# A change to a kernel

A Trainium2 kernel in raw Bass. Each change is traced through the code before it is run; then its result is given, and at the end why.

## The inputs

From the reference program:

~~~python
D_MODEL = 1024
BATCH = 1
SEQ = 128
DEPTH = 2
DEC_BATCH = 1
DEC_SEQ = 256
PAST_LEN = 128
GRID_W = 64
N_MIXERS = 2
N_RWKV_LAYERS = (DEPTH + 1) // 2
N_NA_LAYERS = DEPTH // 2
HEAD_DIM = 64
N_HEADS = D_MODEL // HEAD_DIM
DECAY_LORA = 64
ICLR_LORA = 64
GATE_LORA = 128
WIN_ROWS = 8
WIN_COLS = 16
N_GROUPS = 4
EXPERTS_PER_GROUP = 4
N_EXPERTS = N_GROUPS * EXPERTS_PER_GROUP
TOP_K_IN_GROUP = 2
D_EXPERT = 256
N_MOD = 6
NORM_EPS = 1e-6
GN_EPS = 64e-5
ATTN_BLOCK = 128
kernel_name = 'bidir_rwkv7_natten_hmoe_step'
~~~

The reference program's inputs, by name, type and shape:

~~~text
x_prompt: float32 [1, 128, 1024]
x_sample: float32 [1, 256, 1024]
c: float32 [1, 1024]
state_rwkv: float32 [1, 1, 2, 16, 64, 64]
cache_na_k: float32 [1, 1, 128, 16, 64]
cache_na_v: float32 [1, 1, 128, 16, 64]
c_ctx: float32 [1024]
norm_mix: float32 [2, 1024]
norm_ffn: float32 [2, 1024]
ada_w: float32 [2, 1024, 6144]
ada_b: float32 [2, 6144]
rwkv_mu: float32 [1, 6, 1024]
rwkv_w_r: float32 [1, 1024, 1024]
rwkv_w_k: float32 [1, 1024, 1024]
rwkv_w_v: float32 [1, 1024, 1024]
rwkv_w_o: float32 [1, 1024, 1024]
rwkv_w0: float32 [1, 2, 1024]
rwkv_w1: float32 [1, 2, 1024, 64]
rwkv_w2: float32 [1, 2, 64, 1024]
rwkv_a0: float32 [1, 2, 1024]
rwkv_a1: float32 [1, 2, 1024, 64]
rwkv_a2: float32 [1, 2, 64, 1024]
rwkv_g1: float32 [1, 1024, 128]
rwkv_g2: float32 [1, 128, 1024]
rwkv_k_k: float32 [1, 1024]
rwkv_k_a: float32 [1, 1024]
rwkv_r_k: float32 [1, 16, 64]
rwkv_lnx_g: float32 [1, 1024]
rwkv_lnx_b: float32 [1, 1024]
na_w_qkv: float32 [1, 1024, 3072]
na_w_o: float32 [1, 1024, 1024]
na_rpb: float32 [1, 16, 15, 31]
moe_w_grp: float32 [2, 1024, 4]
moe_b_grp: float32 [2, 4]
moe_w_exp: float32 [2, 1024, 16]
moe_b_exp: float32 [2, 16]
moe_w1: float32 [2, 16, 1024, 256]
moe_w3: float32 [2, 16, 1024, 256]
moe_w2: float32 [2, 16, 256, 1024]
final_norm: float32 [1024]
~~~

## The kernel

This version passes the check below. Parts that the changes do not touch are left out, as marked.

~~~python
from contextlib import ExitStack
import numpy as np
import concourse.bass as bass
from concourse import mybir
F32 = mybir.dt.float32
BF16 = mybir.dt.bfloat16
I32 = mybir.dt.int32
ALU = mybir.AluOpType
ACT = mybir.ActivationFunctionType
AX = mybir.AxisListType
P = 128
D = 1024
DC = D // P
# ... lines 14 to 16 left out
H, HD = 16, 64
NS = 6
PIECE = 2048
# ... lines 20 to 29 left out
LEVELS = (4, 5)
# ... lines 31 to 39 left out
S_Y, S_PF, S_PB, S_AF, S_AB, S_R, S_K, S_V, S_NKK = range(9)
NSLAB = 9
def constants():
    s = np.arange(P)
    same = (s[:, None] // HD) == (s[None, :] // HD)
    out = {
        "c_ident": np.eye(P),
        "c_mean": np.full((P, P), 1.0 / D),
        "c_block": same * 1.0,
    }
    hs = np.zeros((P, DC, H))
    for c in range(DC):
        for p in range(P):
            hs[p, c, 2 * c + p // HD] = 1.0
    out["c_headsum"] = hs.reshape(P, DC * H)
    out["c_headcast"] = np.ascontiguousarray(hs.transpose(2, 1, 0)).reshape(H, DC * P)
    reset = np.ones((P, NT, P + 1))
    reset[:, :, 0] = 0.0
    out["c_reset"] = reset.reshape(P, NT * (P + 1))
    earlier = s[:, None] < s[None, :]
    causal = np.zeros((P, 2, 2, P))
    causal[:, 0, 0], causal[:, 0, 1] = earlier, earlier | np.eye(P, dtype=bool)
    causal[:, 1, 0], causal[:, 1, 1] = earlier.T, earlier.T | np.eye(P, dtype=bool)
    out["c_causal"] = causal.reshape(P, 4 * P)
    level = np.zeros((P, 2, len(LEVELS), HD))
    for i, l in enumerate(LEVELS):
        m = 1 << l
        for d in range(2):
            early = [n for n in range(P) if (n // m) % 2 == d]
            for j, n in enumerate(early):
                for t in range(P):
                    level[t, d, i, j] = float(t // (2 * m) == n // (2 * m) and (t // m) % 2 != d)
    out["c_level"] = level.reshape(P, 2 * len(LEVELS) * HD)
    out["c_lower"] = np.tile(np.tril(np.ones((16, 16)), -1).reshape(1, 256), (P, 1))
    col = np.arange(GRID)
    start = np.clip(col - WIN_C // 2, 0, GRID - WIN_C)[:, None]
    cap = np.where((col[None] >= start) & (col[None] < start + WIN_C), 3e38, -BIG)
    out["c_cap"] = np.concatenate([cap[::-1], cap[::-1]])
    sel = np.zeros((P, 4))
    for g in range(4):
        sel[32 * g + np.arange(4), np.arange(4)] = 1.0
    out["c_sel"] = sel
    fold = np.zeros((P, NG + NE))
    for g in range(4):
        fold[32 * g + np.arange(NG + NE), np.arange(NG + NE)] = 1.0
    out["c_fold"] = fold
    out["c_order"] = np.tile(np.arange(EPG, 0, -1.0), (P, NT)).reshape(P, NT * EPG)
    out["c_count"] = np.concatenate([np.tile(s, (P, 1)), s[:, None] + P * np.arange(2 * NT) + 1,
                                     np.tile(BT * np.arange(1.0, THRESHOLDS + 1), (P, 1)),
                                     np.tile([float(b) for pair in PAIR for b in pair] + [-1.0], (P, 1))], 1)
    return {k: np.ascontiguousarray(v, dtype=np.float32) for k, v in out.items()}
class Kernel:
    def __init__(self, nc, a, ctx):
        self.nc, self.a, self.ctx = nc, a, ctx
        self.taken = 0
        self.arrival = []
        self.used = {}
        self.plan = []
        sb = self.sb
        self.slab = sb("slab", [P, NSLAB, SLAB])
        self.ring = sb("ring", [P, NS, PIECE])
        self.ws = sb("ws", [P, 2 * 4864])
        self.ident = sb("ident", [P, P])
        self.mean = sb("mean", [P, P])
        self.vec = sb("vec", [P, NV])
        self.mod = sb("mod", [P, 96, 2])
        self.silu_c = sb("silu_c", [P, DC, 34])
        self.sel = sb("sel", [P, 4])
        self.eps = sb("eps", [P, 1])
        self.omka = sb("omka", [P, DC])
        self.sgate = sb("sgate", [P, T])
        self.s0t = sb("s0t", [P, 2, DC, HD])
        self.ep0 = sb("ep0", [P, 2, DC, NT])
        self.epe = sb("epe", [P, 2, DC, NT])
        self.headsum = sb("headsum", [P, DC, H])
        self.causal = sb("causal", [P, 2, 2, P], BF16)
        self.level = sb("level", [P, 2, len(LEVELS), HD], BF16)
        self.lower = sb("lower", [P, 256])
        self.ones16 = self.slab[:, S_NKK, 0:88].bitcast(BF16)
        spare = self.slab[:, S_K:S_NKK + 1, DC * T:SLAB].bitcast(I32)
        self.overflow_rows = spare[:, 0, 0:OVER]
        self.block_tokens = spare[:, 1, 0:PAIRS]
        self.block_rows = spare[:, 2, 0:PAIRS]
# ... lines 123 to 128 stand in the diff
    def sb(self, name, shape, dt=F32):
        return self.ctx.enter_context(self.nc.sbuf_tensor(name, shape, dt))
    def sem(self, name):
        self.phase_sems.append(self.nc.alloc_semaphore(name=name))
        return self.phase_sems[-1]
    def block(self):
        def run(body):
            with self.nc.Block() as block:
                body(block)
            self.nc.clear_and_free_semaphores(self.phase_sems)
            self.nc.all_engine_barrier()
            self.phase_sems = []
        return run
    def act3(self, s):
        return self.slab[:, s, 0:DC * T].rearrange("p (c t) -> p c t", c=DC)
    def tok3(self, s):
        return self.slab[:, s, 0:NT * D].rearrange("p (n d) -> p n d", n=NT)
    def p4(self, s):
        return self.slab[:, s, :].rearrange("p (c n t) -> p c n t", c=DC, n=NT)
def cols(w, j):
    return w[:, j * 256:(j + 1) * 256].rearrange("(c p) n -> p c n", p=P)
def add_pieces(k):
    a = k.a
    def whole(src, parts=DC):
        return lambda slot: [(k.ring[:, slot, :].rearrange("p (c n) -> p c n", c=parts), src)]
    def lora_in(slot):
        w = k.ring[:, slot, :].rearrange("p (g c n) -> p g c n", g=2, c=DC)
        return ([(w[:, 0, :, 64 * d:64 * d + 64], a["rwkv_w1"][0, d].rearrange("(c p) n -> p c n", p=P))
                 for d in range(2)]
                + [(w[:, 1, :, 64 * d:64 * d + 64], a["rwkv_a1"][0, d].rearrange("(c p) n -> p c n", p=P))
                   for d in range(2)])
    def gate_in(slot):
        w = k.ring[:, slot, 0:D].rearrange("p (c n) -> p c n", c=DC)
        return [(w, a["rwkv_g1"][0].rearrange("(c p) n -> p c n", p=P))]
    def lora_out(slot):
        return [(k.ring[:, slot, 0:D], a["rwkv_w2"][0].rearrange("d r n -> (d r) n")),
                (k.ring[:, slot, D:2 * D], a["rwkv_a2"][0].rearrange("d r n -> (d r) n"))]
    def gate_out(slot):
# ... lines 167 to 173 stand in the diff
    plan += [lora_out] + [None] * NS + [gate_out] + [whole(cols(a["rwkv_w_o"][0], j)) for j in range(4)] + [None] * 8
    def block_piece(name, layer, b):
        def piece(slot):
            return [(k.ring[:, slot, :], a[name][layer][b].rearrange("(p c) n -> p (c n)", p=P))]
        return piece
    def experts(layer):
        return [block_piece(n, layer, b) for s, pair in enumerate(PAIR) if s != SIDE
                for n in ("moe_w1", "moe_w3", "moe_w2") for b in pair if b < NE]
    plan += experts(0)
    plan += [whole(cols(a["na_w_qkv"][0], j)) for j in range(12)]
    plan += [whole(cols(a["na_w_o"][0], j)) for j in range(4)] + [None] * 2 + experts(1)
    k.plan = plan
    raised = [0] * NS
    for n, piece in enumerate(plan):
        raised[n % NS] += 16 * len(piece(n % NS)) if piece else 0
        k.arrival.append(raised[n % NS])
def load_piece(k, eng, n, first=0):
    if n >= len(k.plan) or k.plan[n] is None:
        return
    slot, before = n % NS, n - NS
    while before >= first and k.plan[before] is None and before not in k.used:
        before -= NS
    if before >= first and before in k.used:
        sem, value = k.used[before]
        eng.wait_ge(sem, value)
    for dst, src in k.plan[n](slot):
        eng.dma_start(dst, src).then_inc(k.ring_in[slot], 16)
def load_side(k, eng, layer, pieces):
    for i in pieces:
        name, e = (("moe_w1", "moe_w3", "moe_w2")[i // 2], PAIR[SIDE][i % 2])
        eng.dma_start(k.side[i], k.a[name][layer][e].rearrange("(p c) n -> p (c n)", p=P)).then_inc(k.side_in, 16)
def take_piece(k, eng, n):
    eng.wait_ge(k.ring_in[n % NS], k.arrival[n])
    return k.ring[:, n % NS, :]
def prefetch(k, eng, first, last):
    for n in range(first + NS, last + NS):
        load_piece(k, eng, n, first)
def piece_cols(w):
    return w.rearrange("p (c n) -> p c n", c=DC)
def load_tokens(k, eng, dst, sem):
    eng.dma_start(dst[:, 0, :], k.a["x_prompt"][0]).then_inc(sem, 16)
    eng.dma_start(dst[:, 1:NT, :], k.a["x_sample"][0].rearrange("(n p) d -> p n d", p=P)).then_inc(sem, 16)
def phase_inputs(k):
    nc, a = k.nc, k.a
    consts_in, vec_in, x_in = k.sem("consts_in"), k.sem("vec_in"), k.sem("x_in")
# ... lines 219 to 225 stand in the diff
    pieces = NS
    rvecs = [("norm_mix", 0, 16), ("norm_ffn", 16, 16), ("final_norm", 32, 8), ("c", 40, 8), ("c_ctx", 48, 8),
             ("rwkv_mu", 56, 48), ("rwkv_k_k", 104, 8), ("rwkv_k_a", 112, 8), ("rwkv_r_k", 120, 8)]
    @k.block()
    def _(block):
        @block.sync
        def _(sp):
            sp.dma_start(k.ident[:], a["c_ident"]).then_inc(consts_in, 16)
            for n, at, m in rvecs[0:5]:
# ... lines 235 to 240 stand in the diff
            for n, at, m in rvecs[5:]:
                act.dma_start(rows[0][at:at + m, :], flat(a[n])).then_inc(vec_in, 16)
            for n, at, m in (("rwkv_w0", 0, 16), ("rwkv_a0", 16, 16), ("rwkv_lnx_g", 32, 8), ("rwkv_lnx_b", 40, 8)):
# ... lines 244 to 254 stand in the diff
            nc.scalar.activation(k.silu_c[:, :, 3:4], c2[:, :, 0:1], ACT.Silu).then_inc(sig_c, 1)
            act.wait_ge(x_t, 4)
            nc.scalar.copy(x3[:, 4:8, :], k.psum[:, 4:8, 0:T]).then_inc(x_half, 1)
        @block.gpsimd
        def _(pool):
# ... lines 260 to 268 stand in the diff
            pe.wait_ge(vec_in, 16 * 14)
            at = 0
            for r in rows:
                n = r.shape[0]
# ... lines 273 to 278 stand in the diff
                    pe.wait_ge(vec_ok, 1)
                for n in range(NT):
                    last = nc.tensor.transpose(k.psum[:, c, n * P:(n + 1) * P], xt[:, n, c * P:(c + 1) * P], k.ident[:])
                last.then_inc(x_t, 1)
        @block.vector
        def _(dve):
            dve.wait_ge(vec_t, 1)
            nc.vector.tensor_copy(k.vec[:], vp).then_inc(vec_ok, 1)
            dve.wait_ge(vec_ok, 1)
            nc.vector.tensor_scalar(k.omka[:], k.vec[:, V_KA:V_KA + 8], -1.0, 1.0, ALU.mult, ALU.add).then_inc(x_half, 1)
            dve.wait_ge(x_t, 8)
            nc.vector.tensor_copy(x3[:, 0:4, :], k.psum[:, 0:4, 0:T]).then_inc(x_half, 1)
def flat(ap):
    names = "abcdef"[:len(ap.shape)]
    s = " ".join(names)
    if len(ap.shape) > 1:
        ap = ap.rearrange(f"{s} -> ({s})")
    return ap.rearrange("(r q) -> r q", q=P)
class Norm:
    ACT_PART, POOL_PART, DVE_PART = (0, 2, 4, 6), (1, 3, 5), (7,)
    SQ = 5000
    def __init__(self, k, name, x_slab, h_slab, tmp_slab, v_gain, mod_at, banks):
        self.k, self.mod_at = k, mod_at
        names = ("squared", "added", "summed", "rooted", "inverted", "spread", "scaled", "gained", "moved")
        (self.squared, self.added, self.summed, self.rooted, self.inverted, self.spread, self.scaled, self.gained, self.moved) = (
            k.sem(f"{name}_{n}") for n in names)
        self.x, self.h, self.tmp = k.act3(x_slab), k.act3(h_slab), k.act3(tmp_slab)
        self.gain = k.vec[:, v_gain:v_gain + DC]
        self.ms, self.rstd = k.psum[:, banks[0], 0:NT], k.psum[:, banks[1], 0:T]
        at = self.SQ
        self.total, self.sq = k.ws[:, at:at + T], [k.ws[:, at + T * (i + 1):at + T * (i + 2)] for i in range(2)]
        at += 3 * T
        self.root, self.inverse = k.ws[:, at:at + NT], k.ws[:, at + 4:at + 4 + NT]
        self.warm = k.ws[:, at + 8:at + 9]
        self.gs = k.ws[:, at + 16:at + 32].rearrange("p (c s) -> p c s", s=2)
    def square(self, act, c):
        dst = self.total if c == 0 else self.sq[c % 2]
        if c >= 3:
            act.wait_ge(self.added, c - 2)
        self.k.nc.scalar.activation(dst, self.x[:, c, :], ACT.Square).then_inc(self.squared, 1)
    def add(self, dve, c):
        dve.wait_ge(self.squared, c + 1)
        if c > 1:
            dve.wait_ge(self.added, c - 1)
        self.k.nc.vector.tensor_tensor(self.total, self.total, self.sq[c % 2], ALU.add).then_inc(self.added, 1)
    def mean_of_total(self, pe, sums=DC - 1):
        pe.wait_ge(self.added, sums)
        for n in range(NT):
            last = self.k.nc.tensor.matmul(self.ms[:, n:n + 1], self.total[:, P * n:P * n + P], self.k.mean[:, 0:1],
                                           start=True, stop=True)
        last.then_inc(self.summed, 1)
    def mean_of(self, c, squares):
        for n in range(NT):
            last = self.k.nc.tensor.matmul(self.ms[:, n:n + 1], squares[:, P * n:P * n + P], self.k.mean[:, 0:1],
                                           start=c == 0 and n == 0, stop=c == DC - 1 and n == NT - 1)
        last.then_inc(self.summed, 1)
    def warm_root(self):
        self.k.nc.scalar.activation(self.warm, self.k.eps[:], ACT.Sqrt).then_inc(self.moved, 1)
    def take_root(self, act, sums):
        act.wait_ge(self.summed, sums)
        self.k.nc.scalar.activation(self.root, self.ms, ACT.Sqrt, bias=self.k.eps[:]).then_inc(self.rooted, 1)
    def invert(self, dve):
        dve.wait_ge(self.rooted, 1)
        self.k.nc.vector.reciprocal(self.inverse, self.root).then_inc(self.inverted, 1)
    def broadcast(self, pe):
        pe.wait_ge(self.inverted, 1)
        for n in range(NT):
            last = self.k.nc.tensor.matmul(self.rstd[:, P * n:P * n + P], self.inverse[:, n:n + 1].to_broadcast([P, P]), self.k.ident[:],
                                           start=True, stop=True)
        last.then_inc(self.spread, 1)
    def scale(self, dve):
        dve.wait_ge(self.spread, 1)
        for c in range(DC):
            self.k.nc.vector.tensor_tensor(self.tmp[:, c, :], self.x[:, c, :], self.rstd, ALU.mult).then_inc(self.scaled, 1)
    def gains(self):
        at = self.mod_at + DC
        self.k.nc.vector.scalar_tensor_tensor(self.gs, self.k.mod[:, at:at + DC, :], 1.0,
                                              self.gain.unsqueeze(2).to_broadcast([P, DC, 2]), ALU.add, ALU.mult).then_inc(self.gained, 1)
    def shift_act(self, act, part):
        act.wait_ge(self.gained, 1)
        for c in part:
            act.wait_ge(self.scaled, c + 1)
            for s, (t0, t1) in enumerate(((0, CTX), (CTX, T))):
                self.k.nc.scalar.activation(self.h[:, c, t0:t1], self.tmp[:, c, t0:t1], ACT.Identity,
                                            bias=self.k.mod[:, self.mod_at + c, s:s + 1], scale=self.gs[:, c, s:s + 1]).then_inc(self.moved, 1)
    def shift_on(self, eng, ops, part):
        eng.wait_ge(self.gained, 1)
        for c in part:
            eng.wait_ge(self.scaled, c + 1)
            for s, (t0, t1) in enumerate(((0, CTX), (CTX, T))):
                ops.tensor_scalar(self.h[:, c, t0:t1], self.tmp[:, c, t0:t1], self.gs[:, c, s:s + 1],
                                  self.k.mod[:, self.mod_at + c, s:s + 1], ALU.mult, ALU.add).then_inc(self.moved, 1)
    def scale_final(self, dve):
        dve.wait_ge(self.spread, 1)
        for c in range(DC):
            self.k.nc.vector.scalar_tensor_tensor(self.h[:, c, :], self.x[:, c, :], self.gain[:, c:c + 1], self.rstd,
                                                  ALU.mult, ALU.mult).then_inc(self.scaled, 1)
# ... lines 376 to 382 stand in the diff
    norm = Norm(k, "mix0", S_Y, S_PF, S_NKK, V_NMIX, 0, (2, 3))
    squares = k.act3(S_AF)
    @k.block()
    def _(block):
# ... lines 387 to 398 stand in the diff
                    norm.broadcast(pe)
            pe.wait_ge(copied, 1)
            for t in range(4):
                last = nc.tensor.transpose(k.psum[:, 1, P * t:P * t + P], rows[:, P * t:P * t + P], k.ident[:])
# ... lines 403 to 409 stand in the diff
            for g in range(4):
                nc.scalar.activation(squares[:, 2 * g:2 * g + 2, :], norm.x[:, 2 * g:2 * g + 2, :], ACT.Square).then_inc(norm.squared, 1)
            norm.take_root(act, 1)
            act.wait_ge(multiplied, DC)
            nc.scalar.copy(rows, k.psum[:, 0, :]).then_inc(copied, 1)
            norm.shift_act(act, (0, 1, 2))
        @block.gpsimd
        def _(pool):
            norm.shift_on(pool, nc.gpsimd, (3, 4))
        @block.vector
        def _(dve):
            for i, m in enumerate((4, 2)):
                dve.wait_ge(norm.squared, 4) if i == 0 else dve.wait_ge(norm.added, 1)
                nc.vector.tensor_tensor(squares[:, 0:m, :], squares[:, 0:m, :], squares[:, m:2 * m, :], ALU.add).then_inc(norm.added, 1)
            dve.wait_ge(norm.added, 2)
            nc.vector.tensor_tensor(norm.total, squares[:, 0, :], squares[:, 1, :], ALU.add).then_inc(norm.added, 1)
            norm.invert(dve)
            norm.scale(dve)
            dve.wait_ge(turned, 1)
            bias = k.vec[:, V_ADAB:V_ADAB + 16].rearrange("p (g t) -> p g t", g=4)
            nc.vector.tensor_tensor(k.mod[:, 0:16, :].rearrange("p (g t) s -> p g t s", g=4), acc,
                                    bias.unsqueeze(3).to_broadcast([P, 4, 4, 2]), ALU.add).then_inc(added, 1)
            dve.wait_ge(added, 1)
            norm.gains()
            norm.shift_on(dve, nc.vector, (5, 6, 7))
def phase_rwkv_project(k):
    nc = k.nc
    first = k.taken
    k.taken += 14
    mixed = k.sem("mixed")
    proj, read_out = k.sem("proj"), k.sem("proj_read")
    step = k.sem("shift_step")
    h, dx = k.act3(S_PF), k.act3(S_PB)
    mix = [k.act3(S_AF), k.act3(S_AB)]
# ... lines 444 to 449 stand in the diff
    @k.block()
    def _(block):
        @block.vector
        def _(dve):
            n = 0
            for t0, t1_ in ((0, CTX), (CTX, T)):
                nc.vector.tensor_tensor(dx[:, :, t0 + 1:t1_ - 1], h[:, :, t0:t1_ - 2], h[:, :, t0 + 2:t1_], ALU.add).then_inc(step, 1)
                nc.vector.tensor_copy(dx[:, :, t0:t0 + 1], h[:, :, t0 + 1:t0 + 2]).then_inc(step, 1)
                nc.vector.tensor_copy(dx[:, :, t1_ - 1:t1_], h[:, :, t1_ - 2:t1_ - 1]).then_inc(step, 1)
            dve.wait_ge(step, 6)
            for g in range(2):
                nc.vector.scalar_tensor_tensor(dx[:, 4 * g:4 * g + 4, :], dx[:, 4 * g:4 * g + 4, :], 0.5,
                                               h[:, 4 * g:4 * g + 4, :], ALU.mult, ALU.subtract).then_inc(step, 1)
            dve.wait_ge(step, 8)
            for i, mu in enumerate(MIX_ORDER):
                if i >= 2:
                    dve.wait_ge(proj, i - 1 if i < 5 else 11)
                for c in range(DC):
                    nc.vector.scalar_tensor_tensor(mix[i % 2][:, c, :], dx[:, c, :], k.vec[:, V_MU + 8 * mu + c:V_MU + 8 * mu + c + 1],
                                                   h[:, c, :], ALU.mult, ALU.add).then_inc(mixed, 1)
        @block.tensor
        def _(pe):
            for i in range(3):
                if i != 1:
                    piece = take_piece(k, pe, first + i // 2)
                w = piece_cols(piece[:, D * (i % 2):D * (i % 2) + D])
                for c in range(DC):
                    pe.wait_ge(mixed, 8 * i + c + 1)
                    last = nc.tensor.matmul(bank(i)[:, 0:T], w[:, c, :], mix[i % 2][:, c, :], start=c == 0, stop=c == DC - 1)
                last.then_inc(proj, 1)
            k.used[first], k.used[first + 1] = (proj, 2), (proj, 3)
            o = 3
            for i in range(3, 5):
                for j in range(4):
                    n = first + 2 + 4 * (i - 3) + j
                    w = piece_cols(take_piece(k, pe, n))
                    for m in range(2):
                        if o >= 8:
                            pe.wait_ge(read_out, o - 7)
                        for c in range(DC):
                            if j == 0 and m == 0:
                                pe.wait_ge(mixed, 8 * i + c + 1)
                            last = nc.tensor.matmul(bank(o)[:, 0:T], w[:, c, m * P:(m + 1) * P], mix[i % 2][:, c, :],
                                                    start=c == 0, stop=c == DC - 1)
                        last.then_inc(proj, 1)
                        o += 1
                    k.used[n] = (proj, o)
            for j in range(4):
                w = piece_cols(take_piece(k, pe, first + 10 + j))
                for n in range(NT):
                    pe.wait_ge(read_out, o - 7)
                    for c in range(DC):
                        if j == 0 and n == 0:
                            pe.wait_ge(mixed, 40 + c + 1)
                        last = nc.tensor.matmul(bank(o)[:, 0:256], mix[1][:, c, n * P:(n + 1) * P], w[:, c, :],
                                                start=c == 0, stop=c == DC - 1)
                    last.then_inc(proj, 1)
                    o += 1
                k.used[first + 10 + j] = (proj, o)
        @block.sync
        def _(sp):
            for n in range(first + NS - 2, first + NS):
                load_piece(k, sp, n, n)
            prefetch(k, sp, first, first + 14)
# ... lines 514 to 521 stand in the diff
            for d in range(2):
                for i in range(2):
                    act.dma_start(k.a["inverses"][d, i].rearrange("(u n) -> u n", u=4)[:, 0:P * P].rearrange("u (s t) -> s u t", t=P),
                                  zeros.rearrange("p (u t) -> p u t", u=4)).then_inc(zero_out, 16)
            act.wait_ge(proj, 1)
            nc.scalar.activation(t1, bank(0)[:, 0:T], ACT.Tanh).then_inc(read_out, 1)
            act.wait_ge(proj, 2)
            nc.scalar.copy(t2, bank(1)[:, 0:T]).then_inc(read_out, 1)
            act.wait_ge(proj, 3)
            nc.scalar.activation(k.sgate[:], bank(2)[:, 0:T], ACT.Sigmoid).then_inc(read_out, 1)
            o = 3
            for dst in (r3, k3):
                for c in range(DC):
                    act.wait_ge(proj, o + 1)
                    nc.scalar.copy(dst[:, c, :], bank(o)[:, 0:T]).then_inc(read_out, 1)
                    o += 1
            for j in range(4):
                for n in range(NT):
                    act.wait_ge(proj, o + 1)
# ... lines 541 to 546 stand in the diff
    k.taken += 1
    names = ("z_done", "z_read", "consts2_in", "scanned", "kk_scaled", "kk_squared", "kk_summed", "kk_copied", "kk_rooted",
             "kk_floored", "kk_inverse", "cast_done", "nkk_ok", "state_in", "state_turned", "state_ok", "edges_ok", "mid_ok",
             "centred", "edge_zero")
    (z_done, z_read, consts2, scanned, kk_scaled, kk_squared, kk_summed, kk_copied, kk_rooted, kk_floored, kk_inverse,
     cast_done, nkk_ok, state_in, state_turned, state_ok, edges_ok, mid_ok, centred, edge_zero) = (k.sem(n) for n in names)
    t1, t2 = k.ws[:, 0:T], k.ws[:, T:2 * T]
    reset = k.ws[:, 768:768 + NT * (P + 1)]
    cast = k.ws[0:H, 1160:1160 + D].rearrange("h (c p) -> h c p", c=DC)
    norm2, norm, inverse = (k.ws[0:H, 2200 + T * i:2200 + T * i + T] for i in range(3))
    mid = [k.ws[:, 3356 + 24 * d:3356 + 24 * d + 24] for d in range(2)]
    state = k.ws[0:HD, 3410:3410 + 2 * D]
    k3, kk, sq = k.act3(S_K), k.act3(S_NKK), k.act3(S_AF)
    rates = k.p4(S_Y)
    def z_bank(d, c):
        return k.psum[:, 3 * d + c % 3, 0:T]
    @k.block()
    def _(block):
        @block.tensor
        def _(pe):
            w = take_piece(k, pe, first)
            def outer(i, src):
                for d in range(2):
                    rows = slice(HD * d, HD * d + HD)
                    for c in range(DC):
                        o = 16 * i + 8 * d + c
                        if c >= 3:
                            pe.wait_ge(z_read, o - 2)
                        elif i:
                            pe.wait_ge(z_read, 8 * (2 * i + d - 1))
                        nc.tensor.matmul(z_bank(d, c), w[rows, D * i + c * P:D * i + c * P + P], src[rows, :],
                                         start=True, stop=True).then_inc(z_done, 1)
            outer(0, t1)
            pe.wait_ge(consts2, 32)
            for c in range(DC):
                pe.wait_ge(kk_squared, c + 1)
                last = nc.tensor.matmul(k.psum[0:H, 6, 0:T], k.headsum[:, c, :], sq[:, c, :], start=c == 0, stop=c == DC - 1)
            last.then_inc(kk_summed, 1)
            outer(1, t2)
            k.used[first] = (z_done, 32)
            pe.wait_ge(z_read, 32)
            pe.wait_ge(state_in, 16)
            for d in range(2):
                for c in range(DC):
                    last = nc.tensor.transpose(k.psum[:, d, HD * c:HD * c + HD], state[:, D * d + c * P:D * d + c * P + P],
                                               k.ident[0:HD, 0:HD])
            last.then_inc(state_turned, 1)
            pe.wait_ge(kk_inverse, 1)
            for c in range(DC):
                if c >= 4:
                    pe.wait_ge(nkk_ok, c - 3)
                nc.tensor.matmul(k.psum[:, 2 + c % 4, 0:T], cast[:, c, :], inverse, start=True, stop=True).then_inc(cast_done, 1)
        @block.sync
        def _(sp):
            sp.dma_start(reset, k.a["c_reset"]).then_inc(consts2, 16)
            sp.dma_start(k.ws[0:H, 1160:1160 + D], k.a["c_headcast"]).then_inc(consts2, 16)
            sp.dma_start(state.rearrange("i (e h j) -> i e h j", e=2, h=H),
                         k.a["state_rwkv"][0, 0].rearrange("e h i j -> i e h j")).then_inc(state_in, 16)
            for i in range(4):
                load_ada(k, sp, i)
            prefetch(k, sp, first, first + 1)
        @block.scalar
        def _(act):
            act.wait_ge(edge_zero, 1)
            for d in range(2):
                if d == 1:
                    act.wait_ge(scanned, 8)
                for c in range(DC):
                    act.wait_ge(z_done, 8 * d + c + 1)
                    nc.scalar.activation(rates[:, c, :, 1:P + 1], z_bank(d, c).rearrange("p (n t) -> p n t", n=NT),
                                         ACT.Sigmoid, bias=k.vec[:, V_W0 + 8 * d + c:V_W0 + 8 * d + c + 1]).then_inc(z_read, 1)
            for c in range(DC):
                act.wait_ge(kk_scaled, c + 1)
                nc.scalar.activation(sq[:, c, :], kk[:, c, :], ACT.Square).then_inc(kk_squared, 1)
            act.wait_ge(kk_summed, 1)
            for d in range(2):
                dst = k.act3((S_AF, S_AB)[d])
                for c in range(DC):
                    act.wait_ge(z_done, 16 + 8 * d + c + 1)
                    nc.scalar.activation(dst[:, c, :], z_bank(d, c), ACT.Sigmoid,
# ... lines 627 to 635 left out
        def _(dve):
# ... lines 637 to 640 left out
            for d in range(2):
                p = k.slab[:, (S_PF, S_PB)[d], :].rearrange("p (c t) -> p c t", c=DC)
                src = k.slab[:, S_Y, :].rearrange("p (c t) -> p c t", c=DC)
# ... lines 644 to 646 left out
            for d in range(2):
                p = k.slab[:, (S_PF, S_PB)[d], :].rearrange("p (n t) -> p n t", t=P + 1)
# ... lines 649 to 660 left out
            for d, (e, n) in enumerate(((k.ep0, 1), (k.epe, 2))):
                nc.vector.tensor_tensor(k.s0t[:, d, :, :], k.psum[:, d, :].rearrange("p (c i) -> p c i", c=DC),
                                        e[:, d, :, n:n + 1].to_broadcast([P, DC, HD]), ALU.mult).then_inc(state_ok, 1)
# ... lines 664 to 668 left out
def load_ada(k, eng, i):
    n, half = divmod(i, 2)
    layer, j = ADA[n]
    src = k.a["ada_w"][layer].rearrange("(c p) n -> p c n", p=P)[:, 4 * half:4 * half + 4, 512 * j:512 * j + 512]
    eng.dma_start(k.ring[:, ADA_SLOTS[i % 4], :].rearrange("p (c n) -> p c n", c=4), src).then_inc(k.ada_in[i % 4], 16)
def phase_scan(k):
    nc = k.nc
    WORDS = 4864
    k.taken += NS
# ... lines 678 to 688 left out
    LV = len(LEVELS)
# ... lines 690 to 700 left out
    class Dir:
# ... lines 702 to 736 left out
        def halves(self, x, level):
            return x.rearrange("p u (b h m) -> p u b h m", h=2, m=1 << level)
# ... lines 739 to 747 left out
    def _(block):
        @block.tensor
        def _(pe):
# ... lines 751 to 794 left out
            def select(m):
                pe.wait_ge(ada_ok, m + 1)
                for t in range(4):
                    last = nc.tensor.matmul(k.psum[:, 2, 4 * t:4 * t + 4], D2[0].rows[:, P * t:P * t + P], k.sel[:],
# ... lines 799 to 805 left out
            for step, q in ROUNDS:
# ... lines 807 to 824 left out
                for i, l in enumerate(LEVELS):
# ... lines 826 to 933 left out
        def _(act):
# ... lines 935 to 966 left out
            for step, q in ROUNDS:
# ... lines 968 to 980 left out
                for i, l in enumerate(LEVELS):
# ... lines 982 to 1004 left out
        def _(dve):
# ... lines 1006 to 1013 left out
            def scaled_rest(d, q, n, odd, r):
# ... lines 1015 to 1017 left out
                res, key = (k.act3(i)[:, bass.ds(2 * q, 2), toks] for i in (S_R, S_K))
# ... lines 1019 to 1031 left out
            def masked(r, d, i):
# ... lines 1033 to 1036 left out
                for part, cols in ((slice(0, P), b.late), (b.early, b.early)):
                    mask = k.causal[part, d, :, cols].unsqueeze(1).to_broadcast([part.stop - part.start, 4, 2, 64])
# ... lines 1039 to 1048 left out
            for step, q in ROUNDS:
# ... lines 1050 to 1058 left out
                for i, l in enumerate(LEVELS):
                    for d, b in enumerate(D2):
                        dve.wait_ge(t_done[d], LV * r + i + 1)
                        src = k.psum[:, b.bank, 0:256].rearrange("p (u b m) -> p u b m", u=4, m=1 << l)
                        mask = k.level[:, d, i, :].rearrange("p (b m) -> p b m", m=1 << l)
# ... lines 1064 to 1110 left out
        def _(pool):
# ... lines 1112 to 1116 left out
            def solve(r):
# ... lines 1118 to 1133 left out
                lower = k.lower[0:64].rearrange("p (i j) -> p i j", i=16)
                nc.gpsimd.tensor_tensor(solution, small, lower, ALU.mult).then_inc(solved, 1)
                nc.gpsimd.tensor_tensor(solution_t, small.rearrange("p i j -> p j i"), lower.rearrange("p i j -> p j i"),
# ... lines 1137 to 1146 left out
            for step, q in ROUNDS:
                odd = q % 2
                r = 4 * step + q
                for d, b in enumerate(D2):
                    n = TILE[step][d]
                    pool.wait_ge(y_ok[d], 2 * r + 2)
                    nc.gpsimd.tensor_copy(b.v.rearrange("p c e n -> p (c e n)"),
                                          k.tok3(S_V)[:, n, bass.ds(256 * q, 256)]).then_inc(staged[d], 1)
# ... lines 1155 to 1171 left out
        def _(sp):
# ... lines 1173 to 1220 left out
            for n in range(k.taken, k.taken + 4):
# ... lines 1222 to 1228 left out
def phase_rwkv_out(k):
    nc = k.nc
    first = k.taken
    k.taken += 13
# ... lines 1233 to 1244 left out
    af, ab, r3, k3, v3, xt, x = (k.act3(S_AF), k.act3(S_AB), k.act3(S_R), k.act3(S_K), k.tok3(S_V), k.tok3(S_NKK), k.act3(S_AB))
    @k.block()
    def _(block):
        @block.tensor
        def _(pe):
# ... lines 1250 to 1265 left out
            for c in range(DC):
                pe.wait_ge(y_squared, c + 1)
                last = nc.tensor.matmul(k.psum[0:H, 2, 0:T], k.headsum[:, c, :], sq[:, c, :], start=c == 0, stop=c == DC - 1)
# ... lines 1269 to 1280 left out
            g2 = take_piece(k, pe, first)
# ... lines 1282 to 1290 left out
            k.used[first] = (g_done, 8)
            for o in range(DC):
                if o % 2 == 0:
                    w = piece_cols(take_piece(k, pe, first + 1 + o // 2))
# ... lines 1295 to 1303 left out
                k.used[first + 1 + o // 2] = (o_done, o + 1)
# ... lines 1305 to 1308 left out
        def _(sp):
# ... lines 1310 to 1312 left out
            prefetch(k, sp, first - NS + 4, first)
# ... lines 1314 to 1350 left out
        def _(dve):
            nc.vector.tensor_scalar(omka2, k.omka[:], 2.0, None, ALU.mult).then_inc(omka2_ok, 1)
            dve.wait_ge(omka2_ok, 1)
            for c in range(DC):
                dve.wait_ge(mean_done, c + 1)
                nc.vector.scalar_tensor_tensor(y[:, c, :], k.psum[:, c % 2, 0:T], -1.0 / HD, y[:, c, :], ALU.mult, ALU.add).then_inc(less_mean, 1)
# ... lines 1357 to 1369 left out
            nc.vector.tensor_scalar(var, k.psum[0:H, 2, 0:T], 1.0 / HD, GN_EPS, ALU.mult, ALU.add).then_inc(var_eps, 1)
# ... lines 1371 to 1403 left out
def phase_router(k, layer, h_slab):
# ... lines 1405 to 1449 left out
    def _(block):
# ... lines 1451 to 1458 left out
        def _(pe):
# ... lines 1460 to 1480 left out
            for n in range(NT):
                for m in range(n + 1):
                    nc.tensor.matmul(k.psum[:, 7, NE * n:NE * n + NE], k.causal[:, 0, 0, :] if m == n else ones,
# ... lines 1484 to 1589 left out
def phase_moe(k, layer, x_slab, name, v_gain, mod_at):
    nc, a = k.nc, k.a
    first = k.taken
    ringed = [(s, kind, g) for s, pair in enumerate(PAIR) if s != SIDE for kind in range(3) for g, b in enumerate(pair) if b < NE]
    k.taken += len(ringed)
# ... lines 1595 to 1598 left out
    over_in = [k.sem(f"moe{layer}_over_in{i}") for i in range(NS)]
# ... lines 1600 to 1603 left out
    got = [k.tok3(S_K), k.tok3(S_V)]
# ... lines 1605 to 1614 left out
    rows = [k.slab[:, S_R, D * i:D * i + D] for i in range(2)]
    cols_ = [k.slab[:, S_Y, D * i:D * i + D].rearrange("p (c s) -> p c s", c=DC) for i in range(2)]
    ys = [k.slab[:, i, 2 * D:3 * D] for i in (S_Y, S_R)]
# ... lines 1618 to 1627 left out
    def taken(pe, s, kind, g):
        if (s, kind, g) in ringed:
            return take_piece(k, pe, first + ringed.index((s, kind, g)))
        i = side_at(s, kind, g)
        if s == SIDE:
            pe.wait_ge(k.side_in, 16 * NS * (layer + 1))
# ... lines 1634 to 1636 left out
    def spent(s, kind, g, event):
        if (s, kind, g) in ringed:
            k.used[first + ringed.index((s, kind, g))] = event
# ... lines 1640 to 1642 left out
    def _(block):
        @block.tensor
        def _(pe):
# ... lines 1646 to 1654 left out
            def inner(s):
                pe.wait_ge(turn_read, 2 * s + 2)
                for kind in range(2):
                    if kind:
                        pe.wait_ge(*((hid_ok, s) if s else (last_ok, 1)))
                    w = [piece_cols(taken(pe, s, kind, g)) for g in groups(s)]
# ... lines 1661 to 1677 left out
            def outer(s):
                w = [taken(pe, s, 2, g).rearrange("p (f n) -> p f n", f=2) for g in groups(s)]
# ... lines 1680 to 1722 left out
        def _(sp):
            prefetch(k, sp, first, first + len(ringed) - 3)
# ... lines 1725 to 1729 left out
            for n in range(first + len(ringed) - 3, first + len(ringed)):
                load_piece(k, sp, n + NS, first)
# ... lines 1732 to 1848 left out
def phase_qkv(k):
    nc, a = k.nc, k.a
    first = k.taken
    k.taken += 12
# ... lines 1853 to 1857 left out
    h, q3, k3, v3 = k.act3(S_Y), k.act3(S_PF), k.act3(S_PB), k.tok3(S_V)
# ... lines 1859 to 1862 left out
    slabs = k.slab[:, S_R:S_K + 1, :].rearrange("p s n -> p (s n)")
    bias = slabs[:, 0:H * 6 * GRID].rearrange("p (h e n) -> p h e n", h=H, e=6)
    k_tok, v_tok = k.slab[:, S_NKK, 0:D], k.slab[:, S_NKK, D:2 * D]
    kc = k.slab[:, S_NKK, 2 * D:3 * D].rearrange("p (c t) -> p c t", c=DC)
# ... lines 1867 to 1869 left out
    def _(block):
        @block.tensor
        def _(pe):
            o = 0
            for j in range(12):
                w = piece_cols(take_piece(k, pe, first + j))
# ... lines 1876 to 1885 left out
                k.used[first + j] = (proj, o)
# ... lines 1887 to 1897 left out
        def _(sp):
            sp.dma_start(k_tok, a["cache_na_k"][0, 0].rearrange("t h d -> t (h d)")).then_inc(ctx_in, 16)
            sp.dma_start(v_tok, a["cache_na_v"][0, 0].rearrange("t h d -> t (h d)")).then_inc(ctx_in, 16)
            prefetch(k, sp, first, first + 12)
# ... lines 1902 to 1907 left out
        def _(act):
# ... lines 1909 to 1919 left out
            for o in range(28):
                act.wait_ge(proj, o + 1)
                if o < 8:
                    nc.scalar.mul(q3[:, o, CTX:T].rearrange("p (r n) -> p r n", n=GRID),
                                  bank(o)[:, CTX:T].rearrange("p (r n) -> p r n", n=GRID)[:, :, ::-1], HD ** -0.5).then_inc(q_lat, 1)
                    nc.scalar.mul(q3[:, o, 0:CTX], bank(o)[:, 0:CTX], HD ** -0.5).then_inc(read_out, 1)
# ... lines 1926 to 1942 left out
def phase_attention(k):
# ... lines 1944 to 1946 left out
    q3, k3, v3, ot = k.act3(S_PF), k.act3(S_PB), k.tok3(S_V), k.act3(S_Y)
    slabs = k.slab[:, S_R:S_K + 1, :].rearrange("p s n -> p (s n)")
    bias = slabs[:, 0:H * 6 * GRID].rearrange("p (h n) -> p h n", h=H)
    v_ctx = k.slab[:, S_NKK, D:2 * D]
    kc = k.slab[:, S_NKK, 2 * D:3 * D].rearrange("p (c t) -> p c t", c=DC)
# ... lines 1952 to 2125 left out
def phase_na_out(k):
    nc = k.nc
    first = k.taken
    k.taken += 6
# ... lines 2130 to 2133 left out
    def _(block):
        @block.tensor
        def _(pe):
            for m in range(DC):
                if m % 2 == 0:
                    w = piece_cols(take_piece(k, pe, first + m // 2))
# ... lines 2140 to 2145 left out
                k.used[first + m // 2] = (done, m + 1)
# ... lines 2147 to 2206 left out
INPUTS = ["x_prompt", "x_sample", "c", "state_rwkv", "cache_na_k", "cache_na_v", "c_ctx", "norm_mix", "norm_ffn",
          "ada_w", "ada_b", "rwkv_mu", "rwkv_w_r", "rwkv_w_k", "rwkv_w_v", "rwkv_w_o", "rwkv_w0", "rwkv_w1", "rwkv_w2",
# ... lines 2209 to 2211 left out
OUTPUTS = [("y_prompt", (1, CTX, D)), ("y_sample", (1, LAT, D)), ("new_state", (1, 1, 2, H, HD, HD)),
           ("new_k", (1, 1, CTX, H, HD)), ("new_v", (1, 1, CTX, H, HD))]
# ... lines 2214 to 2255 left out
~~~

## The check

Each version is built for the chip and then run in the instruction-level simulator with its race detector on. The run must end, and the outputs must be finite and agree with the reference within bounds. A version can fail by a data race, a semaphore race, a deadlock, NaN or inf, wrong values, a read of memory that it has not written, or a refusal by the build. The simulator fills memory that was never written with NaN and refuses most reads of bytes that still belong to an earlier tile.

## Change 1, to the kernel above

~~~diff
--- before.py
+++ after.py
@@ -123,6 +123,8 @@
         self.psum = ctx.enter_context(nc.psum_tensor("psum", [P, 8, 512], F32))
         self.side = [self.slab[:, i, D:D + PIECE] for i in (S_PB, S_AF, S_K, S_V, S_NKK, S_PF)]
         self.side_in = nc.alloc_semaphore(name="side_in")
+        self.head_in = nc.alloc_semaphore(name="head_in")
+        self.head = [self.slab[:, i, 0:PIECE] for i in (S_K, S_V)]
         self.ring_in = [nc.alloc_semaphore(name=f"ring_in{i}") for i in range(NS)]
         self.phase_sems = []
         self.ada_in = [nc.alloc_semaphore(name=f"ada_in{i}") for i in range(4)]
@@ -167,7 +169,7 @@
         return [(k.ring[:, slot, 0:D], a["rwkv_g2"][0])]
     def ada_rows(c):
         return lambda slot: [(k.ring[:, slot, :], a["ada_w"][0, P * c:P * c + P, 0:PIECE])]
-    plan = [ada_rows(c) for c in range(DC)]
+    plan = [ada_rows(c) for c in range(NS)]
     plan += [lora_in, gate_in]
     for n in ("rwkv_w_r", "rwkv_w_k", "rwkv_w_v"):
         plan += [whole(cols(a[n][0], j)) for j in range(4)]
@@ -219,7 +221,6 @@
     vec_t, vec_ok, x_t, x_half = k.sem("vec_t"), k.sem("vec_ok"), k.sem("x_t"), k.sem("x_half")
     sig_c, masks_in = k.sem("sig_c"), k.sem("masks_in")
     rows = [k.ws[0:n, 128 * i:128 * i + 128] for i, n in enumerate((128, 48, 96))]
-    masks = k.ws[:, 512:512 + 4 * P + 2 * len(LEVELS) * HD]
     xt = k.tok3(S_R)
     x3 = k.act3(S_Y)
     vp = k.psum[:, 0, 0:NV]
@@ -235,6 +236,8 @@
                 sp.dma_start(rows[0][at:at + m, :], flat(a[n])).then_inc(vec_in, 16)
             for n in range(pieces):
                 load_piece(k, sp, n)
+            for c in range(NS, DC):
+                sp.dma_start(k.head[c - NS], a["ada_w"][0, P * c:P * c + P, 0:PIECE]).then_inc(k.head_in, 16)
         @block.scalar
         def _(act):
             load_tokens(k, act, xt, x_in)
@@ -244,11 +247,6 @@
                 act.dma_start(rows[1][at:at + m, :], flat(a[n])).then_inc(vec_in, 16)
             act.dma_start(rows[2], flat(a["ada_b"])).then_inc(vec_in, 16)
             act.dma_start(k.mean[:], a["c_mean"]).then_inc(masks_in, 16)
-            act.dma_start(k.sel[:], a["c_sel"]).then_inc(masks_in, 16)
-            act.dma_start(k.headsum[:], a["c_headsum"].rearrange("p (c h) -> p c h", c=DC)).then_inc(masks_in, 16)
-            act.dma_start(k.lower[:], a["c_lower"]).then_inc(masks_in, 16)
-            act.dma_start(masks[:, 0:4 * P], a["c_causal"]).then_inc(masks_in, 16)
-            act.dma_start(masks[:, 4 * P:], a["c_level"]).then_inc(masks_in, 16)
             act.wait_ge(vec_ok, 1)
             c2 = k.vec[:, V_C:V_C + 16].rearrange("p (s c) -> p c s", s=2)
             nc.scalar.activation(k.silu_c[:, :, 2:3], c2[:, :, 1:2], ACT.Silu).then_inc(sig_c, 1)
@@ -260,9 +258,6 @@
             nc.gpsimd.memset(k.silu_c[:, :, 0:2], 0.0).then_inc(sig_c, 1)
             nc.gpsimd.memset(k.silu_c[:, :, 4:34], 0.0).then_inc(sig_c, 1)
             nc.gpsimd.memset(k.eps[:], EPS).then_inc(sig_c, 1)
-            pool.wait_ge(masks_in, 96)
-            nc.gpsimd.tensor_copy(k.causal[:].rearrange("p d k t -> p (d k t)"), masks[:, 0:4 * P]).then_inc(sig_c, 1)
-            nc.gpsimd.tensor_copy(k.level[:].rearrange("p d l t -> p (d l t)"), masks[:, 4 * P:]).then_inc(sig_c, 1)
         @block.tensor
         def _(pe):
             pe.wait_ge(consts_in, 16)
@@ -273,6 +268,7 @@
                 last = nc.tensor.transpose(vp[:, at:at + n], r, k.ident[0:n, 0:n])
                 at += n
             last.then_inc(vec_t, 1)
+            pe.wait_ge(masks_in, 16)
             pe.wait_ge(x_in, 32)
             for c in range(DC - 1, -1, -1):
                 if c == 0:
@@ -376,7 +372,7 @@
 def phase_ada(k):
     nc = k.nc
     first = k.taken
-    k.taken += DC
+    k.taken += NS
     multiplied, copied, turned, added = (k.sem(f"ada_{n}") for n in ("multiplied", "copied", "turned", "added"))
     rows = k.ws[:, 0:512]
     acc = k.psum[:, 1, :].rearrange("p (t g x) -> p g t x", t=4, g=4)[:, :, :, 0:2]
@@ -387,12 +383,17 @@
         @block.tensor
         def _(pe):
             for c in range(DC):
-                w = take_piece(k, pe, first + c)
+                if c < NS:
+                    w = take_piece(k, pe, first + c)
+                else:
+                    pe.wait_ge(k.head_in, 16 * (c - NS + 1))
+                    w = k.head[c - NS]
                 for g in range(4):
                     last = nc.tensor.matmul(k.psum[32 * g:32 * g + 32, 0, :], k.silu_c[:, c, 2:34], w[:, 512 * g:512 * g + 512],
                                             start=c == 0, stop=c == DC - 1)
                 last.then_inc(multiplied, 1)
-                k.used[first + c] = (multiplied, c + 1)
+                if c < NS:
+                    k.used[first + c] = (multiplied, c + 1)
                 if c == 4:
                     norm.mean_of_total(pe, 3)
                 if c == 5:
@@ -403,7 +404,7 @@
             last.then_inc(turned, 1)
         @block.sync
         def _(sp):
-            prefetch(k, sp, first, first + DC - 2)
+            prefetch(k, sp, first, first + NS - 2)
         @block.scalar
         def _(act):
             norm.warm_root()
@@ -444,6 +445,7 @@
     r3, k3, v3 = k.act3(S_R), k.act3(S_K), k.tok3(S_V)
     t1, t2 = k.ws[:, 0:T], k.ws[:, T:2 * T]
     zeros, zero_ok, zero_out = k.slab[:, S_NKK, 0:512], k.sem("zero_ok"), k.sem("zero_out")
+    masks, masks_in, tables_in, masks_ok = k.ws[:, 2000:2000 + 4 * P + 2 * len(LEVELS) * HD], k.sem("late_masks_in"), k.sem("tables_in"), k.sem("masks_ok")
     MIX_ORDER = [1, 4, 5, 0, 2, 3]
     def bank(o):
         return k.psum[:, o % 8, :]
@@ -514,8 +516,16 @@
         @block.gpsimd
         def _(pool):
             nc.gpsimd.memset(zeros, 0.0).then_inc(zero_ok, 1)
+            pool.wait_ge(masks_in, 32)
+            nc.gpsimd.tensor_copy(k.causal[:].rearrange("p d k t -> p (d k t)"), masks[:, 0:4 * P]).then_inc(masks_ok, 1)
+            nc.gpsimd.tensor_copy(k.level[:].rearrange("p d l t -> p (d l t)"), masks[:, 4 * P:]).then_inc(masks_ok, 1)
         @block.scalar
         def _(act):
+            act.dma_start(masks[:, 0:4 * P], k.a["c_causal"]).then_inc(masks_in, 16)
+            act.dma_start(masks[:, 4 * P:], k.a["c_level"]).then_inc(masks_in, 16)
+            act.dma_start(k.sel[:], k.a["c_sel"]).then_inc(tables_in, 16)
+            act.dma_start(k.headsum[:], k.a["c_headsum"].rearrange("p (c h) -> p c h", c=DC)).then_inc(tables_in, 16)
+            act.dma_start(k.lower[:], k.a["c_lower"]).then_inc(tables_in, 16)
             act.wait_ge(zero_ok, 1)
             act.dma_start(k.a["y_rows"].rearrange("(p a) (b n) -> p (a b) n", p=P, n=512),
                           zeros.unsqueeze(1).to_broadcast([P, 4 * T // P, 512])).then_inc(zero_out, 16)
@@ -541,6 +551,7 @@
                     nc.scalar.copy(v3[:, n, 256 * j:256 * j + 256], bank(o)[:, 0:256]).then_inc(read_out, 1)
                     o += 1
             act.wait_ge(zero_out, 80)
+            act.wait_ge(tables_in, 48)
 def phase_rwkv_rates(k):
     nc = k.nc
     first = k.taken
~~~

### Trace

1. The hunks, in diff order.
 - Kernel init: new global semaphore `head_in`; `head` = columns 0:2048 of slabs S_K and S_V.
 - `plan`: 6 `ada_rows` pieces instead of 8, so every later piece index drops by 2.
 - phase_inputs: `masks` view removed; sync adds two DMAs into `k.head`, both on `head_in`; five table DMAs and two gpsimd copies removed; tensor gains a wait of 16 on `masks_in`.
 - phase_ada: `taken += NS`; trips c = 6, 7 read `k.head` after waits on `head_in`; `used` is set for c < 6 only; prefetch ends at `first + NS - 2`.
 - phase_rwkv_project: masks staged at ws 2000:2768, new semaphores `masks_in`, `tables_in`, `masks_ok`; DMAs on scalar, copies on gpsimd, a final scalar wait of 48.

2. Ring indices. Now pieces 0..5 are ada rows, 6 is `lora_in`, 7 `gate_in`, 8..19 are r, k and v, 20 is `lora_out`, 21..26 are None, 27 is `gate_out`. `taken` runs 0, 6, 20, 21, 27. phase_inputs loads 0..5. In phase_ada, `prefetch(k, sp, 0, 4)` loads n = 6..9: n = 6 goes to slot 0 and waits on used[0] = (multiplied, 1); n = 9 goes to slot 3 and waits on (multiplied, 4). In project, first = 6: `range(first + NS - 2, first + NS)` loads 10 and 11 into slots 4 and 5, whose readers were in the previous block, closed by `all_engine_barrier`. Then `prefetch` covers 12..25. n = 12, slot 0, waits on used[6] = (proj, 2); n = 20, slot 2, waits on used[14]; 21..25 are None. Every piece is loaded once, and `k.arrival` is computed from the same plan. Index arithmetic closes.

3. Does shifting slots disturb a user that does not go through the plan? `load_ada` writes `k.ring[:, ADA_SLOTS[i % 4], :]`, and phase_rwkv_rates calls it for i = 0..3 with no wait on a ring reader. Meanwhile tensor does `w = take_piece(k, pe, first)` and reads `lora_out` until (z_done, 32). Before, that piece was 22, slot 4; now it is 20, slot 2. The value of `ADA_SLOTS` is left out and the diff does not alter it. As far as `lora_out` goes, a set safe before only had to avoid slot 4; four distinct slots avoiding both 2 and 4 would have to be {0, 1, 3, 5}. With slot 2 in the set, the DMA would overwrite `lora_out` unordered with its reads. This remains a serious possible data race in a later phase, undecided by the printed lines.

4. Is the `head` memory free? In phase_inputs, xt is S_R, x3 is S_Y, and the row staging is ws. In phase_ada, Norm uses S_Y, S_PF and S_NKK, and squares use S_AF. S_K and S_V are untouched. Project writes k3 and v3 there only after the phase_ada barrier, and tensor has waited for `head_in` 32 before its c = 7 matmuls. `side` overlaps columns 1024:2048 of both slabs, but it holds expert weights; where `load_side` is first called is left out. The `spare` views begin at DC*T = 3072, past 2048. The memory itself closes.

5. The waits on `head_in`. Writers in phase_inputs: `sp.dma_start(k.head[c - NS], ...).then_inc(k.head_in, 16)` for c = 6 and then c = 7, issued back to back with no wait between. phase_inputs contains no wait on `head_in`, and the semaphore is not in `phase_sems`. A block barrier is not a completion wait on these DMAs. Reader in phase_ada: `pe.wait_ge(k.head_in, 16 * (c - NS + 1))`, that is ≥ 16 for c = 6 and ≥ 32 for c = 7.

6. Can the wait of 16 be met by something other than the first DMA? The Trainium skill's DMA page says that a completion is up to 16 separate +1 increments from engines finishing independently, and that two in-flight DMAs sharing one semaphore can meet a ≥ 16 wait with a mixture, before the first has landed. Both sides have 128 partitions outermost, so each can use 16 engines. For example, 15 engines finish DMA 6 while the last lags, and one engine has finished its share of DMA 7: the value is 16, and the c = 6 matmul reads `k.head[0]` with eight partitions possibly unwritten. The same page denies FIFO completion per issuing engine, so the shared sync queue does not order them.

7. Does anything else order DMA 6 before the c = 6 matmul? Tensor has earlier waited for ring_in[0..5], loaded ahead on the same queue, but those are earlier DMAs and say nothing of the head pair. `multiplied` counts tensor work only. No engine waits for `head_in` 16 between the two issues. The wait for 32 is sound, being the full total, but it comes after the c = 6 read. The suspicion holds: a wait that different increments can meet.

8. Other shared semaphores, for contrast. `vec_in` is waited at 16*14, `x_in` at its total 32, ring pieces at whole arrivals per slot, with reloads held by `used`. The new `masks_in` in project gets 2 DMAs and a wait of 32; `tables_in` gets 3 and a wait of 48. All are full totals. Only `head_in` is waited at a partial total.

9. Moved tables. `k.mean` is the only DMA left on the first `masks_in`: 16, matching the tensor wait, and it is first read in phase_ada. headsum is first read in rates; scalar waits for `tables_in` 48 before project ends. causal and level are first read in scan and later; gpsimd copies them in project. Mask widths are 512 + 256 = 768, ending at ws column 2768. Project's t1 and t2 use 0:768, so there is no overlap. Rates reuses 2200 onward after the barrier. gpsimd's copies and its memset of `zeros` touch different bytes, and SBUF to SBUF fp32-to-bf16 copies keep the same operands as before. This closes.

10. Removed `sig_c` increments. gpsimd's last two are gone. Printed users of `sig_c` are increments only; a later tensor wait could lie only in lines shown, and none names it. Nothing is left waiting for a lost count.

11. Weighing. The `head_in` wait of 16 is present on every build and comes in phase_ada, ahead of rates. The possible `ADA_SLOTS` overlap comes later and rests on an unseen constant; it would matter first only if same-queue DMA increments were taken as ordered, which the skill denies. The forecast is a semaphore race on `head_in`, with a data race as the runner-up.

Verdict before the run: it fails with a semaphore race (chance of passing: 8 in 100).

### Result

The version failed with a semaphore race.

~~~text
SemaphoreRace: PE (I-203) waits for semaphore $101 head_in >= 16, which can be met by SP (I-64) (incremented it to 16) and also by SP (I-65) (incremented it to 32): on hardware the wait may pass after either.
~~~

## Trying a fix

Steps 5 to 7 found this: the PE wait for $101 head_in >= 16 (I-203) can be met by increments of either SP DMA (I-64 or I-65). A repair can wait for the full 32. Step 3 also leaves `lora_out` moved from slot 4 to slot 2, likely among the left-out `ADA_SLOTS`; placeholders in the plan restore its slot.

~~~diff
--- before.py
+++ after.py
@@ -170,5 +170,5 @@
     def ada_rows(c):
         return lambda slot: [(k.ring[:, slot, :], a["ada_w"][0, P * c:P * c + P, 0:PIECE])]
-    plan = [ada_rows(c) for c in range(NS)]
+    plan = [ada_rows(c) for c in range(NS)] + [None] * (DC - NS)
     plan += [lora_in, gate_in]
     for n in ("rwkv_w_r", "rwkv_w_k", "rwkv_w_v"):
@@ -373,5 +373,5 @@
     nc = k.nc
     first = k.taken
-    k.taken += NS
+    k.taken += DC
     multiplied, copied, turned, added = (k.sem(f"ada_{n}") for n in ("multiplied", "copied", "turned", "added"))
     rows = k.ws[:, 0:512]
@@ -387,5 +387,5 @@
                     w = take_piece(k, pe, first + c)
                 else:
-                    pe.wait_ge(k.head_in, 16 * (c - NS + 1))
+                    pe.wait_ge(k.head_in, 16 * (DC - NS))
                     w = k.head[c - NS]
                 for g in range(4):
@@ -405,5 +405,5 @@
         @block.sync
         def _(sp):
-            prefetch(k, sp, first, first + NS - 2)
+            prefetch(k, sp, first, first + DC - 2)
         @block.scalar
         def _(act):
~~~

Both head DMAs are counted before either is read, so no other increment can meet the wait. Pieces 6 and 7 become empty; phase_ada then loads 8 to 11 behind (multiplied, 3) to (multiplied, 6), and project starts at 8, loading 12 and 13. Every later piece has its old index, slot and wait. The remaining risk is the moved tables, whose left-out users follow phase_rwkv_project as far as the printed lines show. Chance of passing: 88 in 100.

The patched version passed the check.

The run confirms the patched version in the simulator; it was not run on a chip. The full wait of 32 cures the race but adds more order than needed: the c = 6 matmuls now also wait for the c = 7 load, an overlap given up. One semaphore per load would keep it. The placeholders rest on a guess at the left-out `ADA_SLOTS`, and no run tested them alone, so a second fault is not proven. "Old index, slot and wait" holds for the waits on `used`; the `ring_in` counts that later pieces in slots 0 and 1 wait for are 16 lower than in the first kernel, since pieces 6 and 7 no longer load.

## Why change 1 failed

The deciding rule comes from the message and from the Trainium skill's DMA page: a wait below the total that the DMAs in flight on one semaphore can raise does not show which of them has landed. Before the change, `ada_rows` pieces 6 and 7 came through ring slots 0 and 1 by reloads that waited for `used`, so no two loads in flight shared a semaphore there.

A chip would be exposed too: the page reports stale partitions observed on trn2 from this pattern, so the c = 6 matmul could take stale weights (this kernel: not run on a chip).

The trace in hindsight. The forecast was right. Step 6 decided it, with step 5 giving the two issues and step 7 excluding another order. Step 8 says ring reloads are "held by `used`"; pieces 10 and 11 go through `load_piece(k, sp, n, n)`, which skips that wait, and the barrier holds them, as step 2 has it. Step 9 says "Rates reuses 2200 onward"; `cast` covers ws 1160:2184, so reuse of the mask area starts at column 2000, again behind the barrier. It also says that the copies keep the same operands; their destinations stay, but the source moves from ws 512:1280 to 2000:2768. Step 3's second fault rests on the left-out `ADA_SLOTS`, and no run settles it: the patched version has `lora_out` at piece 22, slot 4, again, so the shift was never run with the race on `head_in` cured.

To carry over. When a change puts several DMAs in flight on one semaphore, compare each wait with the total that all of them can raise; a wait below that total does not show which DMA has landed, even when one queue issued them in order.
